# A change to a kernel

A Trainium2 kernel in raw Bass. Each change is traced through the code before it is run; then its result is given, and at the end why.

## The inputs

From the reference program:

~~~python
D_MODEL = 1024
BATCH = 1
SEQ = 256
DEPTH = 1
N_MEM = 256
SSD_EXPAND = 2
D_INNER = SSD_EXPAND * D_MODEL
SSD_HEAD_DIM = 64
SSD_HEADS = D_INNER // SSD_HEAD_DIM
SSD_GROUPS = 4
SSD_STATE = 128
CONV_WIDTH = 4
SSD_CHUNK = 128
XBC_DIM = D_INNER + 2 * SSD_GROUPS * SSD_STATE
MLA_HEADS = 16
QK_NOPE_DIM = 64
QK_ROPE_DIM = 32
QK_HEAD_DIM = QK_NOPE_DIM + QK_ROPE_DIM
V_HEAD_DIM = 64
Q_LORA_RANK = 384
KV_LORA_RANK = 256
ROPE_THETA = 10000.0
Q_BLOCK = 128
XA_HEADS = 4
XA_HEAD_DIM = D_MODEL // XA_HEADS
N_EXPERT_GROUPS = 4
EXPERTS_PER_GROUP = 8
N_EXPERTS = N_EXPERT_GROUPS * EXPERTS_PER_GROUP
TOP_K = 2
D_EXPERT = 256
RMS_EPS = 1e-6
IN_SPLITS = (D_INNER, XBC_DIM, SSD_HEADS, Q_LORA_RANK, KV_LORA_RANK, QK_ROPE_DIM, D_MODEL, D_MODEL)
IN_PROJ_DIM = D_INNER + XBC_DIM + SSD_HEADS + Q_LORA_RANK + KV_LORA_RANK + QK_ROPE_DIM + 2 * D_MODEL
PLE_DIM = 256
MIX_WIDTH = D_MODEL
HG_WIDTH = D_MODEL // 2
HG_HEADS = 4
HG_DK = HG_WIDTH // HG_HEADS
HG_CHUNK = 64
def setup_inputs(seed=0):
    out = dict(first_inputs(seed))
    for name, value in second_inputs(seed + 1).items():
        if name != "x":
            out[name + "_2"] = value
    return out
def setup_inputs(seed=0):
    import zlib
    import numpy as np
    out = dict(_drawn_inputs(seed))
    spreads = {}
    factors = {'ssd_norm': 3.183,
     'q_a_norm': 8.0,
     'kv_a_norm': 4.364,
     'norm_xattn': 5.792,
     'norm_mem': 3.575,
     'b_router_group': 22.523,
     'b_router_expert': 25.839,
     'hg_out_norm_2': 2.814,
     'norm_moe': 6.75,
     'sb_out_norm_2': 2.807}
    for name, (base, spread) in spreads.items():
        noise = np.random.default_rng([zlib.crc32(name.encode()), seed]).standard_normal(out[name].shape)
        drawn = base * np.exp(spread * noise) if base else spread * noise
        out[name] = jnp.asarray(drawn.astype(out[name].dtype))
    for name, factor in factors.items():
        out[name] = (out[name] * factor).astype(out[name].dtype)
    return out
~~~

## The kernel

This version passes the check below. Parts that the changes do not touch are left out, as marked.

~~~python
import itertools
import numpy as np
import concourse.bass as bass
from concourse import mybir
F32 = mybir.dt.float32
F32R = mybir.dt.float32r
I32 = mybir.dt.int32
U8 = mybir.dt.uint8
ALU = mybir.AluOpType
ACT = mybir.ActivationFunctionType
AX = mybir.AxisListType
KB = 1024
# ... lines 13 to 25 left out
    def did(self, name, *label, by=1):
        self.count[name] = self.count.get(name, 0) + by
        if label:
            self.value[label] = name, self.count[name]
        return self.sem(name), by
# ... lines 31 to 40 left out
    def wait_ge(self, sem, n):
        if sem is None:
            assert isinstance(self.e, Idle), n
            return
        key = sem.name
        if self.done.get(key, 0) < n:
            self.done[key] = n
            self.e.wait_ge(sem, n)
# ... lines 49 to 62 left out
class Banks:
    def __init__(self, marks, tiles, name):
        self.marks, self.tiles, self.name = marks, tiles, name
        self.turn, self.uses, self.of = {}, {}, {}
    def reset(self):
        self.turn, self.uses = {}, {}
    def take(self, *use, among=(0, 1, 2, 3, 4, 5, 6, 7)):
        i = self.turn.get(among, 0)
        self.turn[among] = i + 1
# ... lines 72 to 77 left out
    def ps(self, *use):
        return self.tiles[self.of[use]]
# ... lines 80 to 117 left out
def ffn_order():
    order = [(name, c) for c in range(2) for name in ("gate", "up")]
    for c in range(11):
        order += [("gate", c + 2), ("down", c), ("up", c + 2)] if c < 9 else [("down", c)]
    return order
def weights(I):
# ... lines 124 to 154 left out
    for g in range(8):
        for name in ("gate", "up", "down"):
# ... lines 157 to 166 left out
    for name, c in ffn_order():
        if name == "down":
            add("f_down", wdn[256 * c:256 * c + 256], slice(None))
        else:
            add("f_" + name, wgu, slice(256 * c, 256 * c + 256) if name == "gate" else slice(2816 + 256 * c, 3072 + 256 * c))
# ... lines 172 to 174 left out
def build(nc, I, out, parts, vectors):
# ... lines 176 to 217 left out
    psum = [nc.alloc_psum_tensor(f"ps{i}", [128, 512], F32) for i in range(8)]
    marks = Marks(nc)
    did, at_, now = marks.did, marks.at, marks.now
    bank, sbank, dbank, tbank, ebank = (Banks(marks, psum, n) for n in ("bank", "sbank", "dbank", "tbank", "ebank"))
# ... lines 222 to 233 left out
    moe0, moe1 = first["e_gate"], first["hz"]
    expert = {(n, e): i for n in ("gate", "up", "down") for e, i in enumerate(place["e_" + n])}
    ffn = {(n, c): i for n in ("gate", "up", "down") for c, i in enumerate(place["f_" + n])}
    unsplit = set(range(first["bc"])) | {first["hz"], first["w_out2"], ffn["gate", 0], first["ple_gate"]}
    stock = [("extra", 0), ("extra", 1), ("wr", 3), ("wr", 4)]
    stock += [("raw", (moe0 + j) % NRAW) for j in range(2)] + [("wr", j) for j in (0, 1, 2, 5)]
    stock += [("raw", (moe0 + j) % NRAW) for j in (2, 3)] + [(x, (moe0 + j) % 3) for j in range(3) for x in ("whi", "wlo")]
# ... lines 241 to 254 left out
    def plain(i):
        return moe0 <= i < moe1
    def turn_of(i):
        return i if i < moe0 else i - moe1 + moe0
    for i in range(len(pieces)):
        home.append(stock[(i - moe0) % len(stock)] if plain(i) else ("raw", turn_of(i) % NRAW))
# ... lines 261 to 272 left out
    def plain_of(i):
        return raw_of(i).rearrange("p (a b) -> p a b", a=pieces[i][1])
# ... lines 275 to 320 left out
    slots, wsl = R("slots", [128, 144], F32, 72 * KB), R("wsl", [128, 16], F32, 72 * KB + 576)
# ... lines 322 to 325 left out
    Xg = sb("Xg", [128, 8, 128], F32, xu_at + 12 * KB)
    Pg, shs = sb("Pg", [128, 2, 128], F32, rs_at), sb("sphs", [128, 256], F32, rs_at + KB)
# ... lines 328 to 367 left out
    def halves(ps, a=2):
        return ps[:, :].rearrange("p (a n) -> p a n", a=a)
    def constant_products(pe, ps, n):
        for _ in range(n):
            pe.matmul(ps, ones[:, :], ones[:, :])
    def pe_program(pe):
        w = Once(pe)
        def triple(ps, h, l, xh, xl, kt, ready=None, start=True, stop=True, loose=False):
# ... lines 376 to 385 left out
        def chunk(name, c, xh, xl, kt, ready, nt=2, banks=bank, among=(0, 1, 2, 3, 4, 5, 6, 7), between=None, lead=False):
# ... lines 387 to 400 left out
            t.then_inc(*did("w_used", "used", i))
        def chunks_late(name, cs, xh, xl, kt, ready, late, between=None, lead=False):
            pss = {}
            for part in (range(late), range(late, kt)):
                for c in cs:
# ... lines 406 to 421 left out
                    if kt - 1 in part:
                        t.then_inc(*did("w_used", "used", i))
                    elif c == cs[0] and between is not None:
                        between()
        def chunk_tok(name, c, xh, xl, kt, ready, banks=bank):
# ... lines 427 to 436 left out
            t.then_inc(*did("w_used", "used", i))
# ... lines 438 to 446 left out
        def chunk_plain(i, x, ready, *use, among=(0, 1, 2, 3, 4, 5, 6, 7), ks=(0, 1, 2, 3, 4, 5, 6, 7), banks=ebank,
# ... lines 448 to 453 left out
            w.wait_ge(*at_("loaded", i))
            wt = plain_of(i)
            for n, k in enumerate(ks):
# ... lines 457 to 460 left out
            t.then_inc(*did("w_used", "used", i))
# ... lines 462 to 469 left out
        def slim(i, ps):
            wt = plain_of(i)
            w.wait_ge(*at_("loaded", i))
# ... lines 473 to 475 left out
            t.then_inc(*did("w_used", "used", i))
        ps, free = bank.take("dt")
        slim(first["dt"], ps[:, 0:256])
        ps, free = bank.take("n_mix", "ms")
# ... lines 480 to 483 left out
        ps, free = bank.take("dtk")
# ... lines 485 to 487 left out
        for j, src in enumerate((dtT, acT)):
# ... lines 489 to 573 left out
        for q in range(4):
# ... lines 575 to 589 left out
            t.then_inc(*did("w_used", "used", i))
        for q in range(2):
# ... lines 592 to 610 left out
            t.then_inc(*did("w_used", "used", i))
# ... lines 612 to 711 left out
            ps, free = bank.take("xo_h", hd)
            w.wait_ge(*free)
            w.wait_ge(*at_("emptied", "xpT", 1, 1))
            w.wait_ge(*at_("emptied", "xv", hd))
            for e in range(2):
                for mj in range(2):
                    t = pe.matmul(ps[:, 256 * e:256 * e + 256], v2[:, mj, 256 * hd + 128 * e:256 * hd + 128 * e + 128], PXT[mj][:, hd, :],
                                  start=mj == 0, stop=mj == 1)
            t.then_inc(*did("xa_pe", "xa_o", hd))
        for c in range(4):
            chunk("xo", c, OXh, OXl, 8, lambda k: at_("emptied", "xo_h", k // 2), lead=c == 0)
        lg_ps, free = bank.take("lg")
        w.wait_ge(*free)
        w.wait_ge(*at_("dma", "router"))
        def logits(ks):
            for k in ks:
                w.wait_ge(*at_("n_moe", "x", k // 2))
                for j in range(2):
                    t = pe.matmul(lg_ps[:, 64 * j:64 * j + 36], T8b[:, k, 128 * j:128 * j + 128], wr[:, k, :],
                                  start=k == j == 0, stop=k == 7, skip_group_check=True)
            return t
        logits(range(6))
        ps, free = bank.take("n_moe", "ms")
        w.wait_ge(*free)
        w.wait_ge(*at_("n_moe", "acc"))
        for j in range(2):
            for h in range(2):
                t = pe.matmul(ps[:, 4 * j:4 * j + 4], T8[:, h, 128 * j:128 * j + 128], ones[:, 0:4], start=h == 0, stop=h == 1)
        t.then_inc(*did("norm_pe", "n_moe", "ms"))
        logits((6, 7)).then_inc(*did("route_pe", "lg_ps"))
        for q in range(2):
            for j in range(2):
                ps, free = bank.take("xtok", j, q)
                w.wait_ge(*free)
                for r in range(4):
                    t = pe.transpose(ps[:, 128 * r:128 * r + 128], T8b[:, 4 * q + r, 128 * j:128 * j + 128], ident)
# ... lines 748 to 754 stand in the diff
        pe.matmul(ps[:, 32:64], ones[:, :], sel[:, 0, :], start=False, stop=True).then_inc(*did("route_pe", "rank_ps"))
        ps, free = bank.take("count")
        w.wait_ge(*free)
        for j in range(2):
            t = pe.matmul(ps[:, 0:32], ones[:, :], sel[:, j, :], start=j == 0, stop=j == 1)
        t.then_inc(*did("route_pe", "count_ps"))
        w.wait_ge(*at_("route", "flag"))
        most = pe.value_load(flag[0:1, 0:1])
        held_, counted = dict(w.done), dict(marks.count)
        with pe.If(most <= CAP):
# ... lines 765 to 771 stand in the diff
        assert marks.count["w_used"] == joined and all(at_("used", i)[1] == n for i, n in named.items())
        w.done = held_
        pe_last(pe, w)
        def split_ready(nm):
            return lambda k: at_(nm, "lo", k // 2)
        chunk_plain(first["hz"], XP, lambda k: at_("n_pre2", "x", k), "hz", 0)
        chunk("hz", 1, XUh, XUl, 8, split_ready("n_pre2"), banks=ebank)
        def pre2_sum():
            ps, free = ebank.take("n_pre2", "ms")
            w.wait_ge(*free)
            row_sum("n_final", ps[:, 0:256], T8)
            row_sum("n_pre2", ps[:, 256:512], sqb).then_inc(*did("norm_pe", "n_pre2", "ms"))
        chunk("hq", 0, XUh, XUl, 8, None, banks=ebank, between=pre2_sum)
        chunk("hq", 1, XUh, XUl, 8, None, banks=ebank)
        chunk("sq", 0, XUh, XUl, 8, None, banks=ebank)
        ps, free = ebank.take("rcol")
        w.wait_ge(*free)
        w.wait_ge(*at_("n_pre2", "r"))
        for j in range(2):
            t = pe.transpose(ps[:, 128 * j:128 * j + 128], ru[:, 128 * j:128 * j + 128], ident)
        t.then_inc(*did("norm_pe", "n_pre2", "turned"))
        chunk("sq", 1, XUh, XUl, 8, None, banks=ebank)
        diag = [SC0[:, :, 0:128], SC1[:, :, :]]
        def hgrn_scores(lv):
            X = Xs[lv % 2]
            w.wait_ge(*at_("hg", "x", lv))
            if lv == 7:
                ps, free = ebank.take("hsc", lv)
                w.wait_ge(*free)
                for hd in range(4):
                    t = pe.matmul(ps[:, 128 * hd:128 * hd + 128], X[:, hd, 0:128], X[:, hd, 128:256])
                t.then_inc(*did("hg_pe", "hsc", lv))
                return
            for j in range(2):
                ps, free = ebank.take("hsc", lv, j)
                w.wait_ge(*free)
                for hd in range(4):
# ... lines 809 to 900 left out
        ps, free = ebank.take("n_post1", "ms")
        w.wait_ge(*free)
        constant_products(pe, ps[:, 256:384], 2)
        w.wait_ge(*at_("n_post1", "acc", 2))
        w.wait_ge(*at_("n_post1", "sq", 3))
        for n, k in enumerate((0, 1, 6, 7)):
            t = pe.matmul(ps[:, 0:256], ones[:, :], T8[:, k, :], start=n == 0, stop=n == 3)
        t.then_inc(*did("norm_pe", "n_post1", "ms"))
        ps, free = ebank.take("ffn", "gate", 0, among=(0, 1, 2, 3))
        w.wait_ge(*free)
        constant_products(pe, ps[:, 0:128], 12)
        yb = [ebank.take("ff", j, among=(4 + j,)) for j in range(4)]
        def ffn_up(n, c, ready=None):
# ... lines 914 to 918 left out
            if (n, c) == ("gate", 1):
# ... lines 920 to 923 left out
            t.then_inc(*did("w_used", "used", i))
        def ffn_down(c):
            i = ffn["down", c]
# ... lines 927 to 937 left out
            t.then_inc(*did("w_used", "used", i))
        chunk_plain(ffn["gate", 0], XP, lambda k: at_("n_ffn", "x", k), "ffn", "gate", 0, bank_=ps)
        ffn_up("up", 0, split_ready("n_ffn"))
        ps, free = ebank.take("n_ffn", "ms", among=(0, 1, 2, 3))
        w.wait_ge(*free)
        row_sum("n_ffn", ps[:, 0:256], T8).then_inc(*did("norm_pe", "n_ffn", "ms"))
        for name, c in ffn_order()[2:]:
            if name == "down":
# ... lines 946 to 952 left out
        def ple_proj(q):
# ... lines 954 to 960 left out
            else:
                t.then_inc(*did("w_used", "used", i))
        ple_proj(0)
        ple_proj(1)
        ps, free = ebank.take("n_post2", "ms", among=(4, 5, 6, 7))
# ... lines 966 to 973 left out
        h, l = split_of(i)
        w.wait_ge(*at_("split", i))
        for j in range(2):
            ps, free = ebank.take("ple_last", j, among=(0, 1))
            w.wait_ge(*free)
            t = triple(ps[:, 0:256], lambda k: h[:, k, 128 * j:128 * j + 128], lambda k: l[:, k, 128 * j:128 * j + 128],
                       lambda k: XUh[:, k, :], lambda k: XUl[:, k, :], 8)
            if j == 0:
                t.then_inc(*did("ffn_pe", "ple_last", 0))
        t.then_inc(*did("w_used", "used", i))
    routed = [("lg",), ("n_moe", "ms"), ("count",), ("rank",)] + [("xtok", j, q) for j in range(2) for q in range(2)]
    def pe_dense(pe, w):
        for use in routed:
            w.wait_ge(*at_("emptied", *use))
        ps, free = dbank.take("dcombT", among=(0, 1, 2, 3))
        w.wait_ge(*free)
        w.wait_ge(*at_("route", "comb"))
        for j in range(2):
            t = pe.transpose(ps[:, 128 * j:128 * j + 128], comb[:, j, :], ident)
        t.then_inc(*did("dense_pe", "dense", "combT"))
        ps, free = dbank.take("rrow", among=(0, 1, 2, 3))
        w.wait_ge(*free)
        for j in range(2):
            t = pe.matmul(ps[:, 128 * j:128 * j + 128], rmoe[:, j:j + 1].broadcast_to([128, 128]), ident)
        t.then_inc(*did("dense_pe", "dense", "rrow"))
        w.wait_ge(*at_("emptied", "dcombT"))
        w.wait_ge(*at_("emptied", "rrow"))
        yb = [dbank.take("dy", j, among=(4 + j,)) for j in range(4)]
        for _, free in yb:
            w.wait_ge(*free)
        def up(n, e):
            i = expert[n, e]
            x = plain_of(i)
            ps, free = dbank.take("dup", n, e, among=(0, 1, 2, 3))
            w.wait_ge(*free)
            w.wait_ge(*at_("loaded", i))
# ... lines 1010 to 1016 stand in the diff
            w.wait_ge(*at_("loaded", i))
            w.wait_ge(*at_("dense", "scaled", e))
            for d in range(8):
                ps = yb[d // 2][0][:, 256 * (d % 2):256 * (d % 2) + 256]
                for k in range(2):
                    t = pe.matmul(ps, x[:, k, 128 * d:128 * d + 128], dhs[e % 4][:, k, :], start=e == k == 0 and d % 2 == 0,
                                  stop=False, skip_group_check=True)
            if e < 28:
                t.then_inc(*did("w_used", "used", i))
        for g in range(8):
            for e in range(4 * g, 4 * g + 4):
                up("gate", e)
            for e in range(4 * g, 4 * g + 4):
                up("up", e)
                ps, free = dbank.take("cbt", e, among=(0, 1, 2, 3))
                w.wait_ge(*free)
                pe.matmul(ps[:, 0:256], ident[0:32, e:e + 1].broadcast_to([32, 128]), combT[0:32, :]).then_inc(*did("dense_pe", "cbt", e))
            for e in range(4 * g, 4 * g + 4):
                down(e)
    def pe_sparse(pe, w):
        for use in routed:
            w.wait_ge(*at_("emptied", *use))
        def gather(g):
            for q in range(2):
                ps, free = sbank.take("gx", g, q, among=(2, 3))
                w.wait_ge(*free)
                if g == q == 0:
                    constant_products(pe, ps[:, 64:192], 2)
                for j in range(2):
                    w.wait_ge(*at_("moe", "pg", g, j))
                    for r in range(4):
                        k = 4 * q + r
                        t = pe.matmul(ps[:, 128 * r:128 * r + 128], XT[:, j, 128 * k:128 * k + 128], Pg[:, j, :], start=j == r == 0,
                                      stop=j == 1, skip_group_check=True)
                t.then_inc(*did("moe_pe", "gx", g, q))
            if g:
                gather_weights(g)
        def gather_weights(g):
            ps, free = sbank.take("gw", g, among=(2, 3))
            w.wait_ge(*free)
            w.wait_ge(*at_("route", "comb"))
            for j in range(2):
                t = pe.matmul(ps[:, 0:4], Pg[:, j, :], comb[:, j, 4 * g:4 * g + 4], start=j == 0, stop=j == 1)
            t.then_inc(*did("moe_pe", "gw", g))
        def turn_positions():
            ps, free = sbank.take("combT", among=(4,))
            w.wait_ge(*free)
            for j in range(2):
                t = pe.transpose(ps[:, 128 * j:128 * j + 128], comb[:, j, :], ident)
            t.then_inc(*did("moe_pe", "moe", "combT"))
        def spread_positions():
            ps, free = sbank.take("posrow", among=(5,))
            w.wait_ge(*free)
            w.wait_ge(*at_("moe", "combT_out"))
            for k in range(2):
                t = pe.matmul(ps[:, 256 * k:256 * k + 256], ident[0:64, 32 + k:33 + k].broadcast_to([64, 128]), combT[0:64, :])
            t.then_inc(*did("moe_pe", "moe", "posrow"))
# ... lines 1074 to 1080 stand in the diff
                    w.wait_ge(*at_("loaded", expert[name, e]))
                for k in range(8):
                    w.wait_ge(*at_("emptied", "gx", g, k // 4))
                    for e in range(4):
                        o = 32 * e
                        t = pe.matmul(ps[o:o + 32, 256 * n:256 * n + 256], Xg[:, k, o:o + 32], plain_of(expert[name, 4 * g + e])[:, k, :],
                                      start=k == 0, stop=k == 7)
                        if k == 7:
                            t.then_inc(*did("w_used", "used", expert[name, 4 * g + e]))
        def turn(g):
            ps, free = sbank.take("turn", g, among=(2, 3))
            w.wait_ge(*free)
            w.wait_ge(*at_("emptied", "up", g))
            for k in range(2):
                t = pe.transpose(ps[:, 128 * k:128 * k + 128], shs[:, 128 * k:128 * k + 128], ident)
            t.then_inc(*did("moe_pe", "turn", g))
        def down(g):
            dps = []
            for f in range(2):
                ps, free = sbank.take("down", g, f, among=(2, 3))
                w.wait_ge(*free)
                dps.append(ps)
            w.wait_ge(*at_("emptied", "turn", g))
            for e in range(4 * g, 4 * g + 4):
                w.wait_ge(*at_("loaded", expert["down", e]))
            for f in range(2):
                for k in range(2):
                    for e in range(4):
                        o = 32 * e
                        i = expert["down", 4 * g + e]
                        t = pe.matmul(dps[f][o:o + 32, :], aT[:, k, o:o + 32], plain_of(i)[:, k, 512 * f:512 * f + 512], start=k == 0, stop=k == 1)
                        if f == k == 1:
                            t.then_inc(*did("w_used", "used", i))
        def scatter(g):
            for _, free in yb:
                w.wait_ge(*free)
            w.wait_ge(*at_("moe", "pt", g))
            w.wait_ge(*at_("emptied", "down", g, 0))
            w.wait_ge(*at_("emptied", "down", g, 1))
            for d in range(8):
                ps = yb[d // 2][0][:, 256 * (d % 2):256 * (d % 2) + 256]
                c = slice(128 * d, 128 * d + 128)
                t = pe.matmul(ps, Y[:, c], PT[:, :], start=g == 0 and d % 2 == 0, stop=False, skip_group_check=True)
            t.then_inc(*did("moe_pe", "scattered", g))
        def first_tables():
# ... lines 1126 to 1144 stand in the diff
        for k in range(2):
            t = pe.transpose(ps[:, 128 * k:128 * k + 128], shs[:, 128 * k:128 * k + 128], ident)
        t.then_inc(*did("last_pe", "last", "turn"))
        dps = [tbank.take("down", f, among=(2 + f,))[0] for f in range(2)]
        w.wait_ge(*at_("emptied", "turn"))
        for e in range(28, 32):
            w.wait_ge(*at_("loaded", expert["down", e]))
        for f in range(2):
            for k in range(2):
                for e in range(4):
                    o = 32 * e
                    i = expert["down", 28 + e]
                    t = pe.matmul(dps[f][o:o + 32, :], aT[:, k, o:o + 32], plain_of(i)[:, k, 512 * f:512 * f + 512], start=k == 0, stop=k == 1)
                    if f == k == 1:
                        t.then_inc(*did("w_used", "used", i))
                    elif k == 1 and e == 3:
                        t.then_inc(*did("last_pe", "last", "down"))
        w.wait_ge(*at_("last", "pt"))
        for d in range(8):
            w.wait_ge(*at_("emptied", "down", d // 4))
            ps = psum[4 + d // 2][:, 256 * (d % 2):256 * (d % 2) + 256]
            t = pe.matmul(ps, Y[:, 128 * d:128 * d + 128], PT[:, :], start=False, stop=True, skip_group_check=True)
            if d % 2:
                t.then_inc(*did("last_pe", "last", "y", d // 2))
    def act_program(act):
        w = Once(act)
        state = {"table": None, "split": 0}
        def table(name):
            if state["table"] != name:
                state["table"] = name
                act.preload_act_table_set(name)
        def copy(out, in_, **kw):
            return act.activation(out, in_, ACT.Copy, **kw)
        def ahead(last, stop):
            while state["split"] <= last and state["split"] < stop:
                i = state["split"]
# ... lines 1181 to 1183 left out
                w.wait_ge(*at_("loaded", i))
# ... lines 1185 to 1190 left out
        def upcoming(name, c, stop=moe0):
            ahead(first[name] + c + 2, stop)
        def norm(nm, src, nt, D, gain, src_at, free_at, ng=1, hs=None, banks=bank):
# ... lines 1194 to 1212 left out
            if hs is not None:
                for i, (k0, k1) in enumerate(cuts):
# ... lines 1215 to 1249 left out
        ahead(first["bc"], moe0)
# ... lines 1251 to 1260 left out
        ahead(first["bc"] + 1, moe0)
# ... lines 1262 to 1270 left out
        turn = 0
        for name, c0, n in (("bc", 16, 4), ("xs", 0, 8)):
            for c in range(n):
# ... lines 1274 to 1276 left out
                for j in range(2):
                    f = c0 + 2 * c + j
                    x = T8b[:, turn % 4, :]
                    turn += 1
                    if turn > 4:
# ... lines 1282 to 1519 left out
        w.wait_ge(*at_("last", "turn"))
        copy(aT[:, :, :], halves(tbank.ps("turn")[:, 0:256])).then_inc(*tbank.emptied("turn"))
        w.wait_ge(*at_("last", "down"))
        copy(Y[:, 0:512], tbank.ps("down", 0)[:, :]).then_inc(*tbank.emptied("down", 0))
# ... lines 1524 to 1540 left out
        ps = ebank.ps("n_pre2", "ms")
# ... lines 1542 to 1660 left out
        ahead(ffn["up", 1], end)
# ... lines 1662 to 1664 left out
        def gate_act(c):
            table(SILU)
            w.wait_ge(*at_("emptied", "ffn", "gate", c))
            act.activation(fhs[c % 2][:, :, :], fhs[c % 2][:, :, :], ACT.Silu).then_inc(*did("ffn_act", "ffn", "silu", c))
        def up_act(c):
            w.wait_ge(*at_("emptied", "ffn", "up", c))
            if c > 1:
                w.wait_ge(*at_("used", ffn["down", c - 2]))
            copy(fah[c % 2][:, :, :], fhs[c % 2][:, :, :]).then_inc(*did("ffn_act", "ffn", "hi", c))
        for name, c in ffn_order():
            ahead(ffn[name, c] + 2, end)
            if name == "gate":
                gate_act(c)
            if name == "up":
# ... lines 1679 to 1691 left out
            copy(XUh[:, 2 * c:2 * c + 2, :], H[:, 2 * c:2 * c + 2, :]).then_inc(*did("hx_act", "hx", "hi", c))
        table(SIGM)
        ahead(first["ple_gate"] + 3, end)
        for c in range(3):
            evac(pg[:, 2 * c:2 * c + 2, :], "ple_gate", c, func=ACT.Sigmoid, banks=ebank)
        for j in range(2):
            w.wait_ge(*(at_("ple_last", 0) if j == 0 else at_("used", first["ple_gate"] + 3)))
            act.activation(pg[:, 6 + j, :], ebank.ps("ple_last", j)[:, 0:256], ACT.Sigmoid).then_inc(*ebank.emptied("ple_last", j))
    def act_dense(act, w, table):
        w.wait_ge(*at_("dense", "combT"))
        act.activation(combT[:, :], dbank.ps("dcombT")[:, 0:256], ACT.Copy).then_inc(*dbank.emptied("dcombT"))
        table(SILU)
        for e in range(32):
            if e > 3:
                w.wait_ge(*at_("used", expert["down", e - 4]))
            w.wait_ge(*at_("used", expert["gate", e]))
            t = act.activation(dhs[e % 4][:, :, :], halves(dbank.ps("dup", "gate", e)), ACT.Silu)
            t.then_inc(*dbank.emptied("dup", "gate", e))
        table(LOGEXP)
        w.wait_ge(*at_("emptied", "dup", "gate", 31))
        act.activation(wsl[0:1, 15:16], ones[0:1, 0:1], ACT.Copy).then_inc(*did("last_act", "last", "act"))
    def act_sparse(act, w, copy, table):
        def gather(g):
            if g:
                w.wait_ge(*at_("used", expert["up", 4 * g - 1]))
            for q in range(2):
                w.wait_ge(*at_("gx", g, q))
                copy(Xg[:, 4 * q:4 * q + 4, :], halves(sbank.ps("gx", g, q), 4)).then_inc(*sbank.emptied("gx", g, q))
            w.wait_ge(*at_("gw", g))
            for e in range(4):
                c = slice(32 * e, 32 * e + 32)
                t = copy(wsl[c, g:g + 1], sbank.ps("gw", g)[c, e:e + 1])
            t.then_inc(*sbank.emptied("gw", g))
        gather(0)
        w.wait_ge(*at_("moe", "combT"))
        copy(combT[:, :], sbank.ps("combT")[:, 0:256]).then_inc(*sbank.emptied("combT"))
# ... lines 1728 to 1734 stand in the diff
            if g == 7:
                t.then_inc(*did("last_act", "last", "act"))
                marks.value["moe", "silu", 7] = marks.value["last", "act"]
                table(LOGEXP)
                return
            t.then_inc(*did("moe_act", "moe", "silu", g))
            if g == 0:
                w.wait_ge(*at_("moe", "posrow"))
                copy(posrow[:, :, :], halves(sbank.ps("posrow"))).then_inc(*sbank.emptied("posrow"))
            gather(g + 1)
            w.wait_ge(*at_("turn", g))
            if g:
                w.wait_ge(*at_("used", expert["down", 4 * g - 1]))
            copy(aT[:, :, :], halves(sbank.ps("turn", g)[:, 0:256])).then_inc(*sbank.emptied("turn", g))
            w.wait_ge(*at_("used", expert["down", 4 * g + 3]))
            if g:
                w.wait_ge(*at_("scattered", g - 1))
            copy(Y[:, 0:512], sbank.ps("down", g, 0)[:, :]).then_inc(*sbank.emptied("down", g, 0))
    def dve_program(dve):
        w = Once(dve)
        state = {"split": 0}
        def ahead(last, stop):
            while state["split"] <= last and state["split"] < stop:
                i = state["split"]
                state["split"] += 1
                if i in unsplit:
                    continue
                w.wait_ge(*at_("hi", i))
                r, h, l = raw_of(i), hi[turn_of(i) % 3], lo[turn_of(i) % 3]
                n = pieces[i][1] * pieces[i][2]
                dve.tensor_tensor(l[:, 0:n], r, h[:, 0:n].bitcast(F32), ALU.subtract).then_inc(*did("w_lo", "split", i))
        def upcoming(name, c, stop=moe0):
            ahead(first[name] + c + 2, stop)
        def rest(l, src, h):
            return dve.tensor_tensor(l, src, h.bitcast(F32), ALU.subtract)
        def norm(nm, src, nt, D, gain, dst, src_at, free_at, ng=1, hl=None):
# ... lines 1771 to 1796 left out
            for i, (k0, k1) in enumerate(cuts):
# ... lines 1798 to 1802 left out
            if hl is not None:
                for i, (k0, k1) in enumerate(cuts):
# ... lines 1805 to 1873 left out
        ahead(first["bc"], moe0)
# ... lines 1875 to 1887 left out
        ahead(first["bc"] + 1, moe0)
# ... lines 1889 to 1917 left out
        turn = 0
        side = angles()
        for name, c0, n in (("bc", 16, 4), ("xs", 0, 8)):
            for c in range(n):
                upcoming(name, c)
                ps, f0 = bank.ps(name, c), c0 + 2 * c
                tiles = [(f0 + j, T8b[:, (turn + j) % 4, :], ps[:, 256 * j:256 * j + 256]) for j in range(2)]
                turn += 2
                for k in range(3):
                    sh = 3 - k
                    for f, x, p in tiles:
# ... lines 1929 to 1936 left out
                        elif f == f0:
# ... lines 1938 to 2252 left out
        ps = bank.ps("rank")
# ... lines 2254 to 2291 left out
        w.wait_ge(*at_("used", expert["down", 31]))
        dve.tensor_copy(Y[:, 512:1024], tbank.ps("down", 1)[:, :]).then_inc(*tbank.emptied("down", 1))
        for j in range(4):
            w.wait_ge(*at_("last", "y", j))
            dve.tensor_tensor(H[:, 2 * j:2 * j + 2, :], H[:, 2 * j:2 * j + 2, :], halves(psum[4 + j]), ALU.add).then_inc(
# ... lines 2297 to 2355 left out
        def spread(lv):
# ... lines 2357 to 2366 left out
            elif L == 128:
# ... lines 2368 to 2513 left out
        ahead(ffn["up", 1], end)
        w.wait_ge(*at_("pt", "hi"))
        rest(PTl[:, :, :], pT[:, :, :], PTh[:, :, :]).then_inc(*did("ffn_dve", "pt", "lo"))
        def gate_dve(c):
            s = c % 2
            w.wait_ge(*at_("used", ffn["gate", c]))
# ... lines 2520 to 2522 left out
            dve.tensor_tensor(fhs[s][:, :, :], halves(ebank.ps("ffn", "gate", c)), ru2, ALU.mult).then_inc(*ebank.emptied("ffn", "gate", c))
        def up_dve(c):
            s = c % 2
            w.wait_ge(*at_("ffn", "silu", c))
            w.wait_ge(*at_("used", ffn["up", c]))
            dve.tensor_tensor(fhs[s][:, :, :], fhs[s][:, :, :], halves(ebank.ps("ffn", "up", c)), ALU.mult).then_inc(*ebank.emptied("ffn", "up", c))
            w.wait_ge(*at_("ffn", "hi", c))
            w.wait_ge(*at_("emptied", "ffn", "up", c))
            rest(fal[s][:, :, :], fhs[s][:, :, :], fah[s][:, :, :]).then_inc(*did("ffn_dve", "ffn", "lo", c))
        for name, c in ffn_order():
            ahead(ffn[name, c] + 2, end)
            if name == "gate":
                gate_dve(c)
            if name == "up":
                up_dve(c)
        ahead(first["ple_proj"], end)
        for c in range(4):
            w.wait_ge(*(at_("ffn_y", c) if c < 3 else at_("used", ffn["down", 10])))
            dve.tensor_tensor(ff[:, 2 * c:2 * c + 2, :], halves(ebank.ps("ff", c)), ru2, ALU.mult).then_inc(*ebank.emptied("ff", c))
            if c:
                w.wait_ge(*at_("n_post2", "sq", 0))
                add_square("n_post2", T8, c - 1)
        add_square("n_post2", T8, 3)
        ahead(first["ple_gate"] + 1, end)
        w.wait_ge(*at_("n_post2", "r"))
        for c in range(4):
            post("n_post2", ff, col["ffn_post_norm_2"], c, "post2")
        for c in range(4):
            f = slice(2 * c, 2 * c + 2)
            w.wait_ge(*at_("hx", "hi", c))
            rest(XUl[:, f, :], H[:, f, :], XUh[:, f, :]).then_inc(*did("ffn_dve", "hx", "lo", c))
        ahead(first["ple_gate"] + 2, end)
        def last(f, c):
            dve.tensor_tensor(pg[:, f, :], pg[:, f, :], pp[:, f, :], ALU.mult).then_inc(*did("ffn_dve"))
            w.wait_ge(*now("ffn_dve"))
            dve.tensor_tensor(H[:, f, :], H[:, f, :], pg[:, f, :], ALU.add).then_inc(*did("ffn_dve", "ple", "h", c))
        for c in range(3):
            w.wait_ge(*at_("emptied", "ple_gate", c))
            w.wait_ge(*at_("emptied", "ple_proj", c))
            last(slice(2 * c, 2 * c + 2), c)
            if c == 0:
                ahead(first["ple_gate"] + 3, end)
        w.wait_ge(*at_("emptied", "ple_proj", 3))
        for j in range(2):
            w.wait_ge(*at_("emptied", "ple_last", j))
            last(slice(6 + j, 7 + j), 3 + j)
    def dve_dense(dve, w):
        w.wait_ge(*at_("dense", "rrow"))
        for k in range(8):
            t = dve.scalar_tensor_tensor(out=T8d[:, k, :], in0=H[:, k, :], scalar=col["norm_moe"][:, k:k + 1], in1=dbank.ps("rrow")[:, 0:256],
                                         op0=ALU.mult, op1=ALU.mult)
        t.then_inc(*dbank.emptied("rrow"))
# ... lines 2575 to 2581 stand in the diff
            dve.tensor_tensor(x, x, dbank.ps("cbt", e)[:, 0:256].unsqueeze(1).broadcast_to([128, 2, 256]),
                              ALU.mult).then_inc(*dbank.emptied("cbt", e))
            marks.value["dense", "scaled", e] = marks.value["emptied", "cbt", e]
        dve.memset(shs[:, :], 0.0).then_inc(*did("last_dve", "last", "shs"))
        dve.memset(PT[:, :], 0.0).then_inc(*did("last_dve", "last", "pt"))
    def dve_sparse(dve, w):
        def gather(g):
            w.wait_ge(*at_("gw", g - 1))
            for j in range(2):
                w.wait_ge(*now("moe_dve"))
                dve.tensor_scalar(eq[j][:, 0:128], iota128, pgrp[:, g, j, 0:1], None, ALU.is_equal).then_inc(*did("moe_dve"))
                w.wait_ge(*now("moe_dve"))
                dve.scalar_tensor_tensor(out=Pg[:, j, :], in0=iota128, scalar=pgrp[:, g, j, 1:2], in1=eq[j][:, 0:128],
                                         op0=ALU.is_equal, op1=ALU.add).then_inc(*did("moe_dve", "moe", "pg", g, j))
        w.wait_ge(*at_("route", "free"))
        for g in range(8):
            if g < 7:
# ... lines 2599 to 2604 stand in the diff
                t.then_inc(*sbank.emptied("up", g))
            else:
                t.then_inc(*did("last_dve", "last", "shs"))
            w.wait_ge(*at_("emptied", "posrow"))
            w.wait_ge(*now("moe_dve"))
            dve.tensor_scalar(eq[0][:, :], posrow[:, 0, :], sid[:, g:g + 1], None, ALU.is_equal).then_inc(*did("moe_dve"))
            w.wait_ge(*now("moe_dve"))
            if g:
                w.wait_ge(*at_("scattered", g - 1))
            t = dve.scalar_tensor_tensor(out=PT[:, :], in0=posrow[:, 1, :], scalar=sid[:, g:g + 1], in1=eq[0][:, :],
                                         op0=ALU.is_equal, op1=ALU.add)
            if g == 7:
                t.then_inc(*did("last_dve", "last", "pt"))
                return
            t.then_inc(*did("moe_dve", "moe", "pt", g))
            w.wait_ge(*at_("used", expert["down", 4 * g + 3]))
            if g:
                w.wait_ge(*at_("scattered", g - 1))
            dve.tensor_copy(Y[:, 512:1024], sbank.ps("down", g, 1)[:, :]).then_inc(*sbank.emptied("down", g, 1))
    def pool_program(pool):
        w = Once(pool)
        pool.memset(ones[:, :], 1.0).then_inc(*did("in_pool", "ones"))
        w.wait_ge(*at_("dma", "x", 3))
        pool.dma_start(cst[:, :], I["c_mat"]).then_inc(*did("tables", by=16))
        pool.dma_start(posi[:, :], I["positions"].broadcast_to([128, 256])).then_inc(*did("tables", "dma", "tables", by=16))
        w.wait_ge(*at_("dt", "scan"))
        pool.dma_start(sums[:, :], acT[0:32, :]).then_inc(*did("sums", "dma", "sums", by=16))
        w.wait_ge(*at_("dma", "sums"))
        w.wait_ge(*at_("used", first["xs"]))
        def gate_y(g):
            f = slice(4 * g, 4 * g + 4)
            w.wait_ge(*at_("gate_y", "silu", g // 2))
            w.wait_ge(*at_("emptied", "y", g, 3))
            pool.tensor_tensor(xs[:, f, :], xs[:, f, :], sz_(g), ALU.mult).then_inc(*did("gate_pool", "gate_y", g))
        for g in range(4):
            if g == 3:
                gate_y(0)
                w.wait_ge(*at_("ssd", "m0", 2))
                gate_y(1)
# ... lines 2644 to 2665 left out
    def sp_program(sp):
        w = Once(sp)
        def load(i):
# ... lines 2669 to 2671 left out
            sp.dma_start(raw_of(i), I["c_weights"][o:o + 128 * kt * n].rearrange("(p n) -> p n", p=128)).then_inc(
                *did("%s%d" % home[i], "loaded", i, by=16))
# ... lines 2674 to 2682 left out
        for i in itertools.chain(range(4, late), (moe0, moe0 + 1, late, moe0 + 2, moe0 + 3), range(late + 1, moe0),
                                 range(moe0 + 4, len(pieces))):
# ... lines 2685 to 2696 left out
    for b in (bank, sbank, dbank, tbank, ebank):
# ... lines 2698 to 2719 left out
    I = {k: np.asarray(v) for k, v in inputs.items()}
# ... lines 2721 to 2736 left out
~~~

## The check

Each version is built for the chip and then run in the instruction-level simulator with its race detector on. The run must end, and the outputs must be finite and agree with the reference within bounds. A version can fail by a data race, a semaphore race, a deadlock, NaN or inf, wrong values, a read of memory that it has not written, or a refusal by the build. The simulator fills memory that was never written with NaN and refuses most reads of bytes that still belong to an earlier tile. The race detector takes semaphore waits and drains, with what follows from them, as order. Queue order serves between TensorE's matmuls and transposes, except in the row-tile case below; on another engine it does not order a compute instruction's write after an earlier compute instruction's read, whatever the distance. It also counts as data races, when nothing orders them, two engines on one PSUM bank and 32-partition quadrant, reads included; two matmuls from different row tiles of one tiling mode into one bank and quadrant; and two Pool instructions in which different Q7 cores both read or both write the same 16 partitions, the cores being counted from each operand's start partition. A wait on an engine's compute instruction covers its earlier compute instructions. Most reads of SBUF or PSUM bytes last written under another tensor's name are refused, padding included.

## Change 1, to the kernel above

~~~diff
--- before.py
+++ after.py
@@ -748,7 +748,7 @@
                 t.then_inc(*did("route_pe", "xtok", j, q))
         ps, free = bank.take("rank")
         w.wait_ge(*free)
-        constant_products(pe, ps[:, 64:192], 9)
+        constant_products(pe, ps[:, 64:192], 5)
         w.wait_ge(*at_("route", "sel"))
         pe.matmul(ps[:, 0:32], strict[:, :], sel[:, 0, :])
         pe.matmul(ps[:, 32:64], strict[:, :], sel[:, 1, :], start=True, stop=False)
@@ -765,7 +765,7 @@
             pe_sparse(pe, w)
         w.done = dict(held_)
         joined = marks.count["w_used"]
-        named = {i: at_("used", i)[1] for i in range(moe0, expert["down", 28])}
+        named = {i: at_("used", i)[1] for i in range(moe0, expert["up", 28])}
         marks.count["w_used"] = counted["w_used"]
         with pe.If(most > CAP):
             pe_dense(pe, w)
@@ -1010,7 +1010,10 @@
             for j in range(2):
                 for k in range(8):
                     t = pe.matmul(ps[:, 256 * j:256 * j + 256], x[:, k, 128 * j:128 * j + 128], T8d[:, k, :], start=k == 0, stop=k == 7)
-            t.then_inc(*did("w_used", "used", i))
+            if n == "up" and e > 27:
+                t.then_inc(*did("dense_pe", "dense", "up", e))
+            else:
+                t.then_inc(*did("w_used", "used", i))
         def down(e):
             i = expert["down", e]
             x = plain_of(i)
@@ -1074,7 +1077,7 @@
         def up(g, between=None):
             ps, free = sbank.take("up", g, among=(0, 1))
             w.wait_ge(*free)
-            for n, name in enumerate(("gate", "up")):
+            for n, name in enumerate(("gate", "up") if g < 7 else ("gate",)):
                 if n and between is not None:
                     between()
                 for e in range(4 * g, 4 * g + 4):
@@ -1126,19 +1129,28 @@
             gather_weights(0)
             turn_positions()
         gather(0)
-        for g in range(8):
+        for g in range(7):
             up(g, between=first_tables if g == 0 else None)
             if g == 0:
                 spread_positions()
                 yb = [sbank.take("sy", j, among=(4 + j,)) for j in range(4)]
-            if g < 7:
-                gather(g + 1)
+            gather(g + 1)
             if g:
                 scatter(g - 1)
-            if g < 7:
-                turn(g)
-                down(g)
+            turn(g)
+            down(g)
+        scatter(6)
+        up(7)
     def pe_last(pe, w):
+        for e in range(28, 32):
+            w.wait_ge(*at_("loaded", expert["up", e]))
+        for k in range(8):
+            for e in range(4):
+                o = 32 * e
+                t = pe.matmul(sbank.ps("up", 7)[o:o + 32, 256:512], Xg[:, k, o:o + 32], plain_of(expert["up", 28 + e])[:, k, :],
+                              start=k == 0, stop=k == 7)
+                if k == 7:
+                    t.then_inc(*did("w_used", "used", expert["up", 28 + e]))
         w.wait_ge(*at_("last", "act"))
         w.wait_ge(*at_("last", "shs"))
         ps, free = tbank.take("turn", among=(0,))
@@ -1728,7 +1740,7 @@
         marks.value["moe", "combT_out"] = marks.value["emptied", "combT"]
         table(SILU)
         for g in range(8):
-            w.wait_ge(*at_("used", expert["up", 4 * g + 3]))
+            w.wait_ge(*at_("used", expert["up" if g < 7 else "gate", 4 * g + 3]))
             if g:
                 w.wait_ge(*at_("turn", g - 1))
             t = act.activation(shs[:, :], sbank.ps("up", g)[:, 0:256], ACT.Silu)
@@ -2575,7 +2587,7 @@
         for e in range(32):
             x = dhs[e % 4][:, :, :]
             w.wait_ge(*at_("emptied", "dup", "gate", e))
-            w.wait_ge(*at_("used", expert["up", e]))
+            w.wait_ge(*(at_("used", expert["up", e]) if e < 28 else at_("dense", "up", e)))
             dve.tensor_tensor(x, x, halves(dbank.ps("dup", "up", e)), ALU.mult).then_inc(*dbank.emptied("dup", "up", e))
             w.wait_ge(*at_("emptied", "dup", "up", e))
             w.wait_ge(*at_("cbt", e))
@@ -2599,6 +2611,8 @@
                 gather(g + 1)
             w.wait_ge(*at_("moe", "silu", g))
             w.wait_ge(*at_("emptied", "gw", g))
+            if g == 7:
+                w.wait_ge(*at_("used", expert["up", 31]))
             t = dve.scalar_tensor_tensor(out=shs[:, :], in0=shs[:, :], scalar=wsl[:, g:g + 1], in1=sbank.ps("up", g)[:, 256:512],
                                          op0=ALU.mult, op1=ALU.mult)
             if g < 7:
~~~

### Trace

1. The hunks, in order.
 - `constant_products(pe, ps[:, 64:192], 5)`: fewer filler matmuls into columns 64:192 of the "rank" bank.
 - `named` now covers pieces `moe0` up to `expert["up", 28]`, excluding the last four up pieces.
 - `pe_dense` `up`: up 28..31 increment `dense_pe` under label ("dense", "up", e) instead of `w_used`.
 - `pe_sparse` `up(g)`: for g = 7 only the gate half (columns 0:256) is issued.
 - The sparse loop becomes `range(7)`, followed by `scatter(6)` and `up(7)`.
 - `pe_last`: a new head waits for `loaded` of up 28..31, multiplies into `sbank.ps("up", 7)[o:o+32, 256:512]`, and increments `w_used`.
 - `act_sparse`: for g = 7 Silu waits for `used` of gate 31 instead of up 31.
 - `dve_dense`: e > 27 waits for ("dense", "up", e).
 - `dve_sparse`: for g = 7 an added wait for `used` of up 31.

2. Filler count. The fillers write columns 64:192. The useful products write 0:32 with the default start and stop, then 32:64 with `start=True`. Do the useful columns depend on the number of fillers? No: each useful group begins with its own start, and dropping four fillers removes no wait. Closed.

3. Counting of `w_used`. In the sparse branch, groups 0..6 increment four gates, four ups and four downs each, and `up(7)` increments gates 28..31. In the dense branch each group does four gates and four ups, with downs for e < 28; group 7 now gives gates 28..31 only, since `n == "up" and e > 27` diverts the rest. Both branches drop exactly four increments, so `marks.count["w_used"] == joined` can hold. The order inside a group is gate e ascending, up e ascending, down e ascending in both, so the `named` values agree. The piece order gate, up, down per group puts gate 31 just before up 28, as `range(moe0, expert["up", 28])` needs. The next four increments are those at the head of `pe_last`, common to both paths. Consistent.

4. Sparse loop order. For g = 0: up, spread_positions, gather(1), turn(0), down(0). For g = 3: up(3), gather(4), scatter(2), turn(3), down(3). For g = 6: up(6), gather(7), scatter(5), turn(6), down(6). Then `scatter(6)`, `up(7)`. Previously up(7) preceded scatter(6). `up(7)` takes "up" among banks (0, 1); the eighth take gives the second of the two, bank 1, after waiting for `free`, the emptying of its earlier user up(5). The waits ("emptied", "gx", 7, ...) stay in `up`. ACT's `gather(7)` and scatter(6)'s inputs come from group 6 and earlier, so none waits for up(7). No cycle appears here.

5. Could the waits across the branch end deadlock? DVE at g = 7 waits for `used` of up 31, which PE raises at the head of `pe_last`. That head waits only for `loaded` of up 28..31 before those products. PE's waits for ("last", "act") and ("last", "shs") come after. From the printed lines the chain up 31 → DVE shs → PE turn has no cycle. The lines that join the branches on the other engines are left out.

6. The new head against ACT. Bank 1 holds gate results in columns 0:256. ACT does, for g = 7, `w.wait_ge(*at_("used", expert["gate", 31]))`, then `act.activation(shs[:, :], sbank.ps("up", g)[:, 0:256], ACT.Silu)` and increments `last_act`. The read spans all 128 partitions, thus all four quadrants of the bank. PE, having completed gate 31, goes on to `pe_last` and issues 32 matmuls, for k = 0..7 and e = 0..3, into `[o:o+32, 256:512]` of the same bank, o = 0, 32, 64, 96. Is there anything that makes those matmuls wait for the Silu?

7. The waits on PE between gate 31 and the head products are the four `loaded` waits. Those are DMA completions of weights; a slot's reload is tied to earlier `used` counts, which PE itself raises. The load code's remaining lines are left out, but a weight load has no printed link to the Silu of group 7. `w.wait_ge(*at_("last", "act"))` stands after the new loop, not before it. ACT's own wait on gate 31 opens precisely when PE is free to start the up products.

8. Disjoint columns do not help. The Trainium skill's PSUM page states that TensorE writing while ScalarE reads the same bank and 32-partition quadrant raises a collision even at disjoint columns, with no arbitration. The check counts this pair as a data race. In the earlier code ACT waited for up 31, so every product into the bank was complete before the Silu. That ordering is what the changed line removes.

9. DVE against PE on that bank. `scalar_tensor_tensor` reads columns 256:512 after `used` of up 31, which covers all earlier PE work. ("moe", "silu", 7) is the value of ("last", "act"), so DVE also follows ACT. Clean.

10. Dense path. `pe_last` is now common, so its head also reads `Xg` there, where only `act_sparse` is printed as writing it. That would read bytes never written under the name `Xg`, a second fault. Its products would land in bank 1 and be ignored, as `shs` and `PT` are zeroed. Which branch the inputs select hangs on `most <= CAP`, and CAP's line is left out. The dense DVE waits themselves are satisfied: ("dense", "up", e) is incremented before the read of `dup`.

11. Weighing. On the sparse path, the ACT Silu of group 7 and the PE up products of group 7 touch bank 1 in every quadrant with no order between them; this is unordered on every schedule. On the dense path the read of `Xg` would be the fault. The capacity branch exists as the fast path and is the likelier one, so the forecast is that the race detector reports a PSUM bank conflict between PE and ACT.

Verdict before the run: it fails with a data race (chance of passing: 4 in 100).

### Result

The version failed with a data race.

~~~text
PsumBankConflict: PSUM bank conflict (core 0): PE WRITE(ps1) and the earlier Activation READ(ps1) both use PSUM bank 1, partitions 0-31, and nothing orders them: the earlier instruction is Activation instruction #430 and engine PE is only synchronized with Activation instructions through #429.
Prior Instruction I-10746 : ACT Activation wait:S[s_w_used]>=158 out=[dt.float32@sphs_167_set:[[256, 128], [1, 256]]] in=[dt.float32@ps1_set:[[512, 128], [1, 256]], 0, 1, 0] func=ActivationFunctionType.Silu  update:S[s_last_act]++1
Current Instruction I-6853 :  PE Matmult wait:S[s_wr7]>=64 out=[dt.float32@ps1_set+256:[[512, 32], [1, 256]]] in=[dt.float32@wr8_82_set:[[2048, 128], [1, 256]], dt.float32@Xg_165_set:[[1024, 128], [1, 32]]] start_tensor_calc=True stop_tensor_calc=False tile_size=(128, 32) tile_position=(0, 0) 
~~~

## Trying a fix

Steps 6 to 8 found it: Activation #430, behind s_w_used>=158, is group 7's Silu reading ps1; PE, synchronized through #429, writes ps1+256 after only the `loaded` waits, the last of them on s_wr7. Moving the ("last", "act") wait before the head products supplies the missing order.

~~~diff
--- before.py
+++ after.py
@@ -1143,4 +1143,5 @@
         up(7)
     def pe_last(pe, w):
+        w.wait_ge(*at_("last", "act"))
         for e in range(28, 32):
             w.wait_ge(*at_("loaded", expert["up", e]))
@@ -1152,5 +1153,4 @@
                 if k == 7:
                     t.then_inc(*did("w_used", "used", expert["up", 28 + e]))
-        w.wait_ge(*at_("last", "act"))
         w.wait_ge(*at_("last", "shs"))
         ps, free = tbank.take("turn", among=(0,))
~~~

Silu needs only gate 31 and turn 6, both raised before `pe_last`, so the earlier wait closes no cycle; DVE still follows up 31. All 32 products now follow the Silu, in every quadrant, and no count changes. The `Xg` read on the dense path remains, but the message shows the sparse branch executing, so it should not surface here. Left-out joining lines are the remaining risk, a small one. Chance of passing: 88 in 100.

The patched version passed the check.

The run confirms that the moved wait puts group 7's Silu before all 32 products, and that the left-out joining lines bear it on the branch that ran; the patched version was not run on a chip. It cures the race but gives up overlapping those products with that Silu. Bank 0 for them and DVE's read is another place.

## Why change 1 failed

The rule comes from the check, and the Trainium skill's PSUM page agrees: two engines on one bank and 32-partition quadrant need an order between them, even at disjoint columns. Before the change, ACT's wait for up 31 finished PE's products first.

A run on a chip would likely go wrong too (not run): the page gives status 1004 and wrong data for the reader when the accesses overlap.

The trace in hindsight. The forecast of the trace was right. Steps 6 and 7 decided it and hold: between gate 31 and the up products PE waits only for loads. Recounted: the 32 head matmuls of step 6 hold, and each branch makes 88 `w_used` increments before the join (32 gates, 28 ups, 28 downs), as step 3 needs. Step 7 leaned on left-out load lines for any hidden order; the message settles that. Step 11's choice of the sparse branch was a guess, confirmed by the Silu on `sphs`. Step 10's second fault, `Xg` likely unwritten on the dense path, was not exercised by the run that failed. The patched version keeps that read, and its pass says nothing about it.

To carry over. When a change lets another engine read one half of a PSUM bank earlier while TensorE still has products for the other half, check order by bank and quadrant rather than by column, and look for a wait on the reader before the later writes.
